# A change to a kernel

A Trainium2 kernel in Tile. Each change is traced through the code before it is run; then its result is given, and at the end why.

## The inputs

From the reference program:

~~~python
D_MODEL = 1024
BATCH = 1
SEQ = 256
DEPTH = 2
GRID_W = 64
CTX_LEN = 256
HEAD_DIM = 64
N_MIXERS = 4
GROUP_W = D_MODEL // N_MIXERS
HEADS = GROUP_W // HEAD_DIM
KV_HEADS_A = HEADS // 2
KV_HEADS_D = HEADS // 2
DIFF_DIM = HEAD_DIM // 2
WINDOW = 128
BLOCK_Q = 128
NA_ROWS = 8
NA_COLS = 16
ROPE_BASE = 10000.0
N_EXPERTS = 16
N_EXPERT_GROUPS = 4
EXPERTS_PER_GROUP = N_EXPERTS // N_EXPERT_GROUPS
TOP_K = 2
D_EXPERT = D_MODEL // 2
MOE_BLOCK = 256
ADA_CHUNKS = 6
EPS = 1e-6
NEG = -1e30
F32 = jnp.float32
COL_SIZES = (HEADS * HEAD_DIM, KV_HEADS_A * HEAD_DIM, KV_HEADS_A * HEAD_DIM,
             HEADS * HEAD_DIM, HEADS * HEAD_DIM, HEADS * HEAD_DIM,
             HEADS * 2 * DIFF_DIM, HEADS * 2 * DIFF_DIM, HEADS * HEAD_DIM,
             HEADS * HEAD_DIM, KV_HEADS_D * HEAD_DIM, KV_HEADS_D * HEAD_DIM)
D_IN = sum(COL_SIZES)
kernel_name = "hybrid_headgroup_diffusion_moe_trunk"
_drawn_inputs = setup_inputs
def setup_inputs(seed: int = 0) -> dict:
    key = jax.random.key(seed)
    ks = jax.random.split(key, 23)
    D = D_MODEL
    def nrm(k, shape, s):
        return jax.random.normal(k, shape, jnp.float32) * s
    def gain(k, shape):
        return 1.0 + 0.02 * jax.random.normal(k, shape, jnp.float32)
    return {
        "x": nrm(ks[0], (BATCH, SEQ, D), 1.0),
        "c": nrm(ks[1], (BATCH, D), 1.0),
        "ctx": nrm(ks[2], (BATCH, CTX_LEN, D), 1.0),
        "c_ctx": nrm(ks[3], (D,), 1.0),
        "ada_w": nrm(ks[4], (DEPTH, D, ADA_CHUNKS * D), 0.25 * D ** -0.5),
        "ada_b": nrm(ks[5], (DEPTH, ADA_CHUNKS * D), 0.02),
        "norm_mix_g": gain(ks[6], (DEPTH, D)),
        "norm_ffn_g": gain(ks[7], (DEPTH, D)),
        "w_in": nrm(ks[8], (DEPTH, D, D_IN), D ** -0.5),
        "qk_g_win": gain(ks[9], (DEPTH, 2, HEAD_DIM)),
        "qk_g_na": gain(ks[10], (DEPTH, 2, HEAD_DIM)),
        "qk_g_diff": gain(ks[11], (DEPTH, 2, DIFF_DIM)),
        "qk_g_gqa": gain(ks[12], (DEPTH, 2, HEAD_DIM)),
        "sink_win": nrm(ks[13], (DEPTH, HEADS), 0.5),
        "rpb_na": nrm(ks[14], (DEPTH, HEADS, 2 * NA_ROWS - 1, 2 * NA_COLS - 1), 0.1),
        "lambda_diff": nrm(ks[15], (DEPTH, 4, DIFF_DIM), 0.1),
        "out_gain": gain(ks[16], (DEPTH, D)),
        "w_out": nrm(ks[17], (DEPTH, D, D), D ** -0.5),
        "router_w": nrm(ks[18], (D, N_EXPERTS), D ** -0.5),
        "router_b": nrm(ks[19], (N_EXPERTS,), 0.01),
        "w_gate": nrm(ks[20], (DEPTH, N_EXPERTS, D, D_EXPERT), D ** -0.5),
        "w_up": nrm(ks[21], (DEPTH, N_EXPERTS, D, D_EXPERT), D ** -0.5),
        "w_down": nrm(ks[22], (DEPTH, N_EXPERTS, D_EXPERT, D), D_EXPERT ** -0.5),
    }
def setup_inputs(seed=0):
    import zlib
    import numpy as np
    out = dict(_drawn_inputs(seed))
    spreads = {}
    factors = {'norm_mix_g': 5.553,
     'norm_ffn_g': 3.436,
     'qk_g_win': 8.0,
     'qk_g_na': 8.0,
     'qk_g_diff': 8.0,
     'qk_g_gqa': 8.0,
     'sink_win': 8.0,
     'rpb_na': 6.792,
     'lambda_diff': 4.655,
     'out_gain': 8.0}
    for name, (base, spread) in spreads.items():
        noise = np.random.default_rng([zlib.crc32(name.encode()), seed]).standard_normal(out[name].shape)
        drawn = base * np.exp(spread * noise) if base else spread * noise
        out[name] = __import__('jax').numpy.asarray(drawn.astype(out[name].dtype))
    for name, factor in factors.items():
        out[name] = (out[name] * factor).astype(out[name].dtype)
    return out
~~~

## The kernel

This version passes the check below. Parts that the changes do not touch are left out, as marked.

~~~python
import math
from contextlib import ExitStack, nullcontext
import numpy as np
import concourse.bass as bass
import concourse.tile as tile
from concourse import mybir
from concourse.ap import dram_disjoint_views
from concourse.masks import make_identity
F32 = mybir.dt.float32
F32R = mybir.dt.float32r
F16 = mybir.dt.float16
BF16 = mybir.dt.bfloat16
# ... lines 13 to 16 left out
D = 1024
L = 2
# ... lines 19 to 21 left out
NE = 16
# ... lines 23 to 36 left out
GROUPS = ("C", "B", "A", "D")
CHUNKS = dict(A=("Aq", "Akv"), B=("Bq", "Bk", "Bv"), C=("Cq", "Ck", "Cv"), D=("Dq", "Dkv"))
ADAN = (0, 3, 5, 5, 4, 4, 5, 5, 4, 5)
CH = dict(Aq=0, Akv=256, Bq=512, Bk=768, Bv=1024, Cq=1280, Ck=1536, Cv=1792, Dq=2048, Dkv=2304)
YC = dict(A=0, B=2, C=4, D=6)
def body(tc, a, dbg=None):
    nc = tc.nc
    ctx = ExitStack()
    V, S, G, PE = nc.vector, nc.scalar, nc.gpsimd, nc.tensor
    def pool(name, bufs=1, space=None, stack=None, side=None):
        kw = {} if space is None else dict(space=space)
        if side is not None:
# ... lines 49 to 75 left out
    def add_ring(pl, tag, order):
        rings[tag] = pl
        for i in range(len(order)):
            pl.tile([128, 2048], F32, name=f"w{tag}{i}", bufs=1)
        slots_free.extend((tag, i) for i in order)
# ... lines 81 to 90 left out
    def stream(out, in_):
        with tc.issue_after(state["dma"]) if state["dma"] is not None else nullcontext():
# ... lines 93 to 106 left out
    def next_w(nm):
        if not issued:
            pump()
        n, tag, t = issued.pop(0)
        assert n == nm, (n, nm)
        used.append(tag)
        return t
    def done_w(n=1):
        for _ in range(n):
            slots_free.append(used.pop(0))
        pump()
    ada_q = []
    def jobs_ada(n):
        for _ in range(n):
            l, cg, k = ada_q.pop(0)
            jobs.append((f"ada{l}{cg}", 2048, a["ada_w"][l, 128 * k:128 * k + 128, 2048 * cg:2048 * cg + 2048]))
    for l in range(L):
# ... lines 124 to 127 left out
    order = [nm for g in GROUPS for nm in CHUNKS[g]]
    def job_in(l, nm):
        jobs.append((f"in{l}{nm}", 256, a["w_in"][l, :, CH[nm]:CH[nm] + 256]))
    for l in range(L):
        if l == 0:
            job_in(0, order[0])
# ... lines 134 to 137 left out
        for i, nm in enumerate(order):
# ... lines 139 to 145 left out
        for e in range(NE + 1):
            for hk in range(2):
                for nm in ("w_gate", "w_up"):
                    if e < NE:
# ... lines 150 to 171 left out
    X = {}
    def load_X(p, src, ts, dma):
        xx = p.tile([128, len(ts), D], F32, name=f"x{ts[0]}")
        for i, t in enumerate(ts):
            X[t] = xx[:, i]
            dma(X[t], src[128 * t:128 * t + 128])
# ... lines 178 to 243 left out
    modT = [const.tile([128, 2, 32], F32, name=f"modT{l}") for l in range(L)]
    amd = dram.tile([32, 512], F32, name="amd")
    acur = {}
    def ada_step(scr):
# ... lines 248 to 255 left out
        w = next_w(f"ada{l}{cg}")
# ... lines 257 to 259 left out
        done_w()
# ... lines 261 to 274 left out
    def ada_block(j, scr):
        pa = psum(("ada", "o")[j % 2])
        with tc.high_priority(200):
            for h in range(2):
                w = next_w(f"blk{j}")
# ... lines 280 to 282 left out
                done_w()
# ... lines 284 to 318 left out
    def lambdas(l):
# ... lines 320 to 323 left out
        V.tensor_reduce(lamt[:, 0:2], t, axis=AX.X, op=OP.add)
# ... lines 325 to 328 left out
    def stat(t, scr):
        ss = small.tile([128, 2], F32, name="ss")
        junk = scr.tile([128, 512], F32, name="z", bufs=2).bitcast(BF16)
        S.activation(junk, X[t], AF.Square, accum_out=ss[:, 0:1])
        rsqrt(ss[:, 1:2], ss[:, 0:1], D)
        return ss[:, 1:2]
    def make_hT(l, hTh, hTl, scr, ready):
        gs = small.tile([128, 2, 8], F32, name="gs", bufs=1)
        for s in range(2):
            xns = []
            for t in (2 * s, 2 * s + 1):
                ready(t)
                r = stat(t, scr)
                xn = scr.tile([128, D], F32, name="xn", bufs=4)
                V.tensor_scalar(xn, X[t], r, None, op0=OP.mult)
# ... lines 344 to 369 left out
    def split_w(nm, pl, tag, bufs):
        w = next_w(nm)
# ... lines 372 to 379 left out
        done_w()
        return wp
    def products(acc, hT, wp, t, ks, first=True, last=True):
        hh, hl = hT
# ... lines 384 to 388 left out
    def begin(hT, scr, ws):
        hTh, hTl = hT
        gs = small.tile([128, 2, 8], F32, name="gs", bufs=1)
        xns = []
        def norm(t):
            r = stat(t, scr)
            xn = scr.tile([128, D], F32, name="xn", bufs=4)
            V.tensor_scalar(xn, X[t], r, None, op0=OP.mult)
            xns.append(xn)
        nm = order[0]
        wp = split_w(f"in0{nm}", ws, "ws", 5)
        pp = [psum("mm") for _ in range(2)]
        accs = [pp[t // 2][:, 256 * (t % 2):256 * (t % 2) + 256] for t in range(4)]
        for kp in range(4):
# ... lines 403 to 423 left out
            for t in range(4):
                products(accs[t], hT, wp, t, range(2 * kp, 2 * kp + 2), t % 2 == 0, t % 2 == 1)
# ... lines 426 to 428 left out
    class Mixer:
# ... lines 430 to 434 left out
        def project(self, nm, tiles, done):
            l = self.l
            begun = self.begun.pop(nm, None)
            if begun is None:
                with prefer(l, -70, 0):
                    wp = split_w(f"in{l}{nm}", self.ws, "ws", 5)
            n = ADAN[order.index(nm)] if l == 0 else 0
            for i, t in enumerate(tiles):
                if begun is None:
                    acc = psum_x("mm", l, 3)[:, 0:256]
                    products(acc, self.hT, wp, t, range(8))
# ... lines 446 to 449 left out
                if later is not None:
                    self.pending.append(later)
                for _ in range(n * (i + 1) // len(tiles) - n * i // len(tiles)):
# ... lines 453 to 456 left out
        def heads(self, nm, g, nh, d, rope, isq, v=None):
# ... lines 458 to 464 left out
            dst = [self.st.tile([128, 4, nq], F32R, name=tag, bufs=self.nst[tag]) for _ in range(units // 4)]
            def done(t, acc):
# ... lines 467 to 471 left out
                V.tensor_reduce(ss[:, :nh], sq.rearrange("p (h d) -> p h d", d=d), axis=AX.X, op=OP.add)
                if v is not None:
# ... lines 474 to 548 left out
        def soft(self, s, t, k0, key, h, z, scale=-1.0):
# ... lines 550 to 561 left out
            V.tensor_reduce(nm[:, 0:1], s[:, k0:512], axis=AX.X, op=OP.min)
# ... lines 563 to 576 left out
        def attend(self, key, st):
# ... lines 578 to 586 left out
            for j in range(2):
                PTs = [self.sm.tile([128, 4, 256], F32, name="PT", bufs=self.nPT) for _ in range(2)]
# ... lines 589 to 652 left out
        def out_pass(self, keys, w, ts, gate, scr, eng):
            for t in ts:
                for h in range(2):
# ... lines 656 to 662 left out
                    x = X[t][:, 512 * h:512 * h + 512]
                    eng.tensor_add(x, x, z)
                yield t
    h2d = [dram.tile([512 - 256 * l, D], F32, name=f"h2d{l}") for l in range(L)]
    yd = [dram.tile([1024 - 512 * l, D], F32, name=f"yd{l}") for l in range(L)]
    x1d = dram.tile([256, D], F32, name="x1d")
    class Moe:
        order = staticmethod(pinned)
        def __init__(self, l, tiles, pers, scr):
            self.l, self.tiles, self.scr = l, tiles, scr
            nt = self.nt = len(tiles)
            CAP = self.CAP = CAPS[l]
            self.tiles_m = 4 if CAP > 64 else 2
            self.posm = pers.tile([128, nt, NE], F32, name="posm")
# ... lines 677 to 699 left out
        def persistent(self, pers):
            nt, CAP = self.nt, self.CAP
            self.wts = pers.tile([128, nt, 2], F32, name="wts")
            self.idx_g = pers.tile([CAP, NE], I32, name="idxg")
            self.idx64 = pers.tile([128, NE], I32, name="idx64")
            self.idx32 = pers.tile([128, NE], I32, name="idx32") if CAP > 64 else None
            self.idv = pers.tile([128, nt, NE, 2], F16, name="idv")
            self.isl = pers.tile([128, 2, 2, NE], F32, name="isl")
            self.ydv = dram_disjoint_views(yd[self.l][:, :], 2 * NE)
            self.gb, self.sb = {}, {}
            l, scr = self.l, self.scr
            nfg = scr.tile([128, D], F32, name="h2", bufs=3)
            nc.scalar.dma_start(nfg, bass.AP(tensor=a["norm_ffn_g"].tensor, offset=a["norm_ffn_g"].offset + l * D,
                                             ap=[[0, 128], [1, D]]))
            for s in range(2):
                gb = self.gb[s] = scr.tile([128, D], F32, name=f"gb{s}")
                sb = self.sb[s] = scr.tile([128, D], F32, name=f"sb{s}")
# ... lines 717 to 719 left out
        def keep(self, i, t, r, ex):
            h2 = self.scr.tile([128, D], F32, name="h2", bufs=3)
            nc.scalar.activation(h2, X[t], AF.Copy, scale=r)
# ... lines 723 to 725 left out
        def token_tile(self, t):
# ... lines 727 to 730 left out
            for hk in range(2):
                pt = psum("tr").rearrange("p (q n) -> p q n", n=128)
                for k in range(4):
                    PE.transpose(pt[:, k], X[t][:, 512 * hk + 128 * k:512 * hk + 128 * k + 128], ident)
# ... lines 735 to 747 left out
        def route(self):
# ... lines 749 to 756 left out
            def rank(src, g, nm):
# ... lines 758 to 762 left out
                V.tensor_reduce(rk, d, axis=AX.X, op=OP.add)
# ... lines 764 to 768 left out
            V.tensor_reduce(gsc, sel4, axis=AX.X, op=OP.add)
# ... lines 770 to 778 left out
            if self.late is not None:
# ... lines 780 to 788 left out
        def tables(self, oh, M, pp):
# ... lines 790 to 797 left out
            def rest():
                V.tensor_mul(wv, oh, score.unsqueeze(1).to_broadcast([128, 2, nt, 16]))
                V.tensor_reduce(w2, wv, axis=AX.X, op=OP.add)
                V.tensor_add(wsum, w2[:, 0], w2[:, 1])
                V.reciprocal(wsum, wsum)
                V.tensor_mul(self.wts.rearrange("p t k -> p k t"), w2, wsum.unsqueeze(1).to_broadcast([128, 2, nt]))
                V.tensor_reduce(self.mx[:, 0:1], pp[:, n16:n16 + 16], axis=AX.X, op=OP.max)
                V.tensor_copy(self.mxi, self.mx[0:1, 0:1])
            self.rest = rest
        def slot_batch(self, e0, n, bank="o"):
# ... lines 808 to 816 left out
            def spread():
                pr = psum("S")
                self.order(PE.matmul(pr[:, 0:n], lhsT=C["rep64"][:CAP], rhs=dd[:CAP, :n], start=True, stop=True))
                V.tensor_scalar(self.idx64[:, c4], pr[:, 0:n], 2.0, C["half"][:, 0:1], op0=OP.mult, op1=OP.add)
                if CAP > 64:
                    self.order(PE.matmul(pr[:, 8:8 + n], lhsT=C["rep32"][:CAP], rhs=dd[:CAP, :n], start=True, stop=True))
# ... lines 823 to 827 left out
        def start(self):
            spread = self.slot_batch(0, 2)
            self.gsl = []
            for i in range(2):
                gt = t4k.tile([128, D], F32, name="t4k", bufs=4)
# ... lines 833 to 835 left out
            spread()
            self.slot_batch(2, 2, "S")()
        def slots(self, n, pos_ap, idv_ap, p_i, scr):
            nt = self.nt
            for i in range(nt):
                o_ = scr.tile([128, 128], F16, name="ohs", bufs=16)
                V.tensor_scalar(o_[:, :n], iot1[:, :n], pos_ap(i), None, op0=OP.is_equal)
                self.order(PE.matmul(p_i, lhsT=o_[:, :n], rhs=idv_ap(i), start=i == 0, stop=i == nt - 1))
        def gather(self, gt, ix):
            G.indirect_dma_start(out=gt, out_offset=None, in_=h2d[self.l][:, :],
                                 in_offset=bass.IndirectOffsetOnAxis(ap=ix, axis=0),
                                 bounds_check=128 * self.nt - 1, oob_is_err=False)
        def scatter(self, ix, y, parts, view=None):
            yo = yd[self.l] if view is None else self.ydv[view]
            G.indirect_dma_start(out=yo.rearrange("r (h n) -> (r h) n", h=parts),
                                 out_offset=bass.IndirectOffsetOnAxis(ap=ix, axis=0),
                                 in_=y, in_offset=None, bounds_check=256 * self.nt * parts - 1, oob_is_err=False)
        def to_xT(self, gt, n):
            xT = self.p2.tile([128, 8, 128], F32, name="xT", bufs=2)[:, :, :n]
            for hk in range(2):
                pt = psum("tr").rearrange("p (q n) -> p q n", n=128)
                for k in range(4):
                    self.order(PE.transpose(pt[:, k, :n], gt[:n, 512 * hk + 128 * k:512 * hk + 128 * k + 128], ident[:n, :n]))
                evac(xT[:, 4 * hk:4 * hk + 4], pt[:, :, :n], every=2)
            return xT
        def tokens(self, e):
            xT = self.to_xT(self.gsl[e % 2], self.CAP)
            if e + 2 < NE:
                self.gather(self.gsl[e % 2][:self.CAP], self.idx_g[:, e + 2:e + 3])
            return xT
        def first(self, e, between=None):
            l, CAP = self.l, self.CAP
            xT = self.xt.pop(e)
            pa = psum("mm")
            pb = psum(("ada", "o")[e % 2]) if CAP > 64 else None
            for hk in range(2):
                w = [next_w(f"e{l}"), next_w(f"e{l}")]
                for k in range(4):
                    for c in range(self.tiles_m):
                        m = 128 // self.tiles_m
                        t = c % (64 // m)
                        self.order(PE.matmul(pa[m * c:m * c + m], lhsT=xT[:, 4 * hk + k, m * t:m * t + m],
                                             rhs=w[m * c // 64][:, k], start=hk == 0 and k == 0, stop=hk == 1 and k == 3))
                if CAP > 64:
                    for k in range(4):
                        for c in range(4):
                            self.order(PE.matmul(pb[32 * c:32 * c + 32, 0:256], lhsT=xT[:, 4 * hk + k, 64:96],
                                                 rhs=w[c // 2][:, k, 256 * (c % 2):256 * (c % 2) + 256],
                                                 start=hk == 0 and k == 0, stop=hk == 1 and k == 3))
                done_w(2)
                if hk == 0 and between is not None:
                    between()
            return pa, pb
        def tk(self):
            t = t4k.tile([128, D], F32, name="t4k", bufs=4)
            self.sg2 = t[64:128, 0:256]
            return t[0:64, 0:512], t[0:64, 512:1024]
        def wide(self):
            t = t4k.tile([128, D], F32, name="t4k", bufs=4)
            return t[:, 0:512], t[:, 512:1024]
        def hidden(self, pa, pb):
            p2 = self.p2
            sg, h = self.tk()
            S.activation(sg, pa[0:64], AF.Silu)
            V.tensor_mul(h, sg, pa[64:128])
            pt = psum("tr").rearrange("p (q n) -> p q n", n=64)
            n = 4
            for k in range(4):
                self.order(PE.transpose(pt[:, k], h[:, 128 * k:128 * k + 128], ident[0:64, 0:64]))
            if pb is not None:
                h2 = p2.tile([64, 256], F32, name="hh2", bufs=2)
                S.activation(self.sg2, pb[0:64, 0:256], AF.Silu)
                V.tensor_mul(h2, self.sg2, pb[64:128, 0:256])
                for k in range(2):
                    self.order(PE.transpose(pt[:, 4 + k], h2[:, 128 * k:128 * k + 128], ident[0:64, 0:64]))
                n = 6
            hT = p2.tile([128, 8 if self.CAP > 64 else 4, 64], F32, name="hT", bufs=2 if self.CAP > 64 else 1)
            S.activation(hT[:, :n], pt[:, :n], AF.Copy)
            self.hT = hT
        def second(self, e):
# ... lines 916 to 923 stand in the diff
                        m = 128 // self.tiles_m
# ... lines 925 to 938 stand in the diff
            for i, h in ((0, slice(0, 512)), (1, slice(512, 768)))[:2 if self.CAP > 64 else 1]:
                S.activation(g[:, h], self.g5[1][:, h], AF.Copy, scale=self.isl[:, i, 1, e:e + 1])
                V.scalar_tensor_tensor(g[:, h], self.g5[0][:, h], self.isl[:, i, 0, e:e + 1], g[:, h],
                                       op0=OP.mult, op1=OP.add)
            return g
        def store(self, e, py, py2):
            p2 = self.p2
            g = self.gates(e)
            y = p2.tile([128, 512], F32, name="y", bufs=2)
            V.tensor_mul(y, py, g[:, 0:512])
            self.scatter(self.idx64[:, e:e + 1], y, 2, 2 * e)
            if py2 is not None:
                y2 = p2.tile([128, 256], F32, name="y2", bufs=2)
                V.tensor_mul(y2, py2[:, 0:256], g[:, 512:768])
                self.scatter(self.idx32[:, e:e + 1], y2, 4, 2 * e + 1)
        def experts(self, p2):
            self.p2, self.xt = p2, {}
            self.start()
            self.fetch(0)
# ... lines 958 to 963 stand in the diff
            return self.slot_batch(e + 4, 4, "S") if e % 4 == 0 and e + 4 < NE else None
        def fetch(self, e):
            if e < NE:
                self.xt[e] = self.tokens(e)
        def next(self, e, p):
            def between():
                self.hidden(*p)
                spread = self.later_slots(e)
                self.fetch(e + 2)
                if spread is not None:
                    spread()
                self.rows_back()
            if e + 1 < NE:
                return self.first(e + 1, between)
            self.hidden(*p)
        def rows_back(self):
            pass
        def overflow(self):
            l, nt, CAP, p2 = self.l, self.nt, self.CAP, self.p2
            state["dma"] = None
            v = nc.values_load(self.mxi[:1, :1], min_val=0, max_val=512)
            with tc.If(v > CAP):
                ecol = p2.tile([128, 1], F32, name="ecol")
                V.memset(ecol, 0.0)
                with tc.For_i(0, NE, 1) as ei:
                    eq = p2.tile([128, 16], F32, name="eq")
                    V.tensor_scalar(eq, iot[:, 0:16], ecol, None, op0=OP.is_equal)
                    V.tensor_scalar(ecol, ecol, 1.0, None, op0=OP.add)
                    pe_ = p2.tile([128, nt, 16], F32, name="pe_")
                    eqb = eq.unsqueeze(1).to_broadcast([128, nt, 16])
                    V.tensor_mul(pe_, self.posm, eqb)
                    pos = p2.tile([128, nt], F32, name="pos")
                    V.tensor_reduce(pos, pe_, axis=AX.X, op=OP.add)
                    idc = p2.tile([128, nt, 2], F16, name="idc")
                    for k in range(2):
                        V.tensor_mul(pe_, self.idv[:, :, :, k], eqb)
                        idf = p2.tile([128, nt], F32, name="idf")
                        V.tensor_reduce(idf, pe_, axis=AX.X, op=OP.add)
                        V.tensor_copy(idc[:, :, k], idf)
                    for b in range(-(-(128 * nt - CAP) // 128)):
                        posb = p2.tile([128, nt], F32, name="posb")
                        V.tensor_scalar(posb, pos, -float(CAP + 128 * b), None, op0=OP.add)
                        pi = psum("o")
                        self.slots(128, lambda i: posb[:, i:i + 1], lambda i: idc[:, i], pi[:, 0:2], p2)
                        ix = p2.tile([128, 2], I32, name="ix")
                        V.tensor_add(ix, pi[:, 0:2], C["offs"])
                        self.gather(self.gsl[0], ix[:, 0:1])
                        y = self.general(ei, self.to_xT(self.gsl[0], 128))
                        for c in range(2):
                            h = slice(512 * c, 512 * c + 512)
                            z = p2.tile([128, 512], F32, name="y", bufs=2)
                            for s, op in enumerate((OP.is_lt, OP.is_ge)):
                                ms = p2.tile([128, 1], F32, name="ms")
                                V.tensor_scalar(ms, ix[:, 1:2], 512.0, None, op0=op)
                                g = p2.tile([128, 512], F32, name="wk", bufs=2)
                                r = mod_row(l, s, 5) + c
                                nc.sync.dma_start(g, amd[r:r + 1].to_broadcast([128, 512]))
                                if s:
                                    V.scalar_tensor_tensor(z, g, ms, z, op0=OP.mult, op1=OP.add)
                                else:
                                    V.tensor_scalar(z, g, ms, None, op0=OP.mult)
                            V.tensor_mul(y[:, h], y[:, h], z)
                        self.scatter(ix[:, 1:2], y, 1)
        def general(self, ei, xT):
            l, p2 = self.l, self.p2
            pgs = []
            for nm in ("w_gate", "w_up"):
                pg = psum("mm")
                for k in range(8):
                    wk = p2.tile([128, 1, 512], F32, name="wk", bufs=2)
                    nc.sync.dma_start(wk, a[nm][l, bass.ds(ei, 1), 128 * k:128 * k + 128].rearrange("e p n -> p e n"))
                    PE.matmul(pg, lhsT=xT[:, k], rhs=wk[:, 0], start=k == 0, stop=k == 7)
                pgs.append(pg)
            sg, h = self.wide()
            S.activation(sg, pgs[0], AF.Silu)
            V.tensor_mul(h, sg, pgs[1])
# ... lines 1040 to 1046 stand in the diff
                py = psum("S")
                for f in range(4):
                    wk = p2.tile([128, 1, 512], F32, name="wk", bufs=2)
                    nc.sync.dma_start(wk, a["w_down"][l, bass.ds(ei, 1), 128 * f:128 * f + 128,
                                                      512 * hf:512 * hf + 512].rearrange("e p n -> p e n"))
                    PE.matmul(py, lhsT=hT[:, f], rhs=wk[:, 0], start=f == 0, stop=f == 3)
# ... lines 1053 to 1065 stand in the diff
            self.tw = self.twp[:, :, 0:3 * NE].rearrange("p t (e x) -> p t e x", x=3)
            self.wsum = pers.tile([128, self.nt], F32, name="wsum")
            self.h2s = {}
        def keep(self, i, t, r, ex):
            hi, lo = self.h2s[i] = [t4k.tile([128, D], F32R, name="t4k", bufs=4) for _ in range(2)]
            def late():
                V.scalar_tensor_tensor(lo, X[t], r, hi.bitcast(F32), op0=OP.mult, op1=OP.subtract)
            with tc.issue_after(ex):
                S.activation(hi, X[t], AF.Copy, scale=r)
            self.late = late
            if i < self.nt - 1:
                late()
        def modulated(self, xT, px, d):
            sc, sh = self.gs[:, 0, d:d + 1], modT[self.l][:, 0, 16 + d:17 + d]
            if d % 2:
                V.tensor_scalar(xT, px, sc, sh, op0=OP.mult, op1=OP.add)
            else:
                S.activation(xT, px, AF.Identity, bias=sh, scale=sc)
        def tables(self, oh, M, pp):
            nt, scr, tw = self.nt, self.scr, self.tw
            n16 = 16 * nt
            wsum = self.wsum
            for t in range(nt):
                G.tensor_scalar(tw[:, t, :, 0], iot[:, 0:16], 0.0, C["tok"][:, t:t + 1], op0=OP.mult, op1=OP.add)
            G.tensor_copy(self.twp[:, :, 3 * NE:], tw[:, :, 0, 0:1])
            ms = scr2[:, 0, 0:nt, 0:NE]
            V.tensor_mul(ms, M, self.score)
            V.tensor_reduce(self.mx[:, 0:1], pp[:, n16:n16 + 16], axis=AX.X, op=OP.max)
            def rest():
                V.tensor_reduce(wsum, ms, axis=AX.X, op=OP.add)
                V.reciprocal(wsum, wsum)
                V.tensor_mul(ms, ms, wsum.unsqueeze(2).to_broadcast([128, nt, 16]))
                V.tensor_copy(tw[:, :, :, 1], ms)
                V.tensor_sub(tw[:, :, :, 2], ms, tw[:, :, :, 1].bitcast(F32))
                V.tensor_copy(self.mxi, self.mx[0:1, 0:1])
            self.rest = rest
        def onehot(self, e0):
            p2, nt, n = self.p2, self.nt, 4
            self.OH = []
            for t in range(nt):
                o = p2.tile([128, n, 2, 64], F32R, name=f"OH{t}")
                V.tensor_tensor(o, iot1[:, 0:64].unsqueeze(1).unsqueeze(1).to_broadcast([128, n, 2, 64]),
                                self.posm[:, t, e0:e0 + n].unsqueeze(2).unsqueeze(3).to_broadcast([128, n, 2, 64]),
                                op=OP.is_equal)
                self.OH.append(o)
        def batch(self, e0):
            p2, nt, n, OH = self.p2, self.nt, 4, self.OH
            xT = p2.tile([128, 8, 64 * n], F32, name="xTb")
            for dp in range(4):
                px = psum(("tr", "mm")[dp % 2]).rearrange("p (d n) -> p d n", d=2)
                for j in range(2):
                    d = 2 * dp + j
                    for i in range(2 * nt):
                        self.order(PE.matmul(px[:, j].rearrange("p (e x) -> p e x", x=64),
                                             lhsT=self.h2s[i % nt][i // nt][:, 128 * d:128 * d + 128],
                                             rhs=OH[i % nt][:, :, 0], start=i == 0, stop=i == 2 * nt - 1))
                for j in range(2):
                    self.modulated(xT[:, 2 * dp + j], px[:, j], 2 * dp + j)
            for e in range(n):
                self.xt[e0 + e] = xT[:, :, 64 * e:64 * e + 64]
        def weights(self, e0):
            p2, nt, n, OH = self.p2, self.nt, 4, self.OH
            pw = psum("S")
            for e in range(n):
                for t in range(nt):
                    self.order(PE.matmul(pw[:, 8 * e:8 * e + 4], lhsT=OH[t][:, e].rearrange("p c x -> p (c x)"),
                                         rhs=self.twp[:, t, 3 * (e0 + e):3 * (e0 + e) + 4], start=t == 0, stop=t == nt - 1))
            sw = p2.tile([128, n, 3], F32, name="sw", bufs=2)
            pv = pw[:, 0:8 * n].rearrange("p (e x) -> p e x", x=8)
            V.tensor_copy(sw[:, :, 0:1], pv[:, :, 0:1])
            V.tensor_reduce(sw[:, :, 1:2], pv[:, :, 1:3], axis=AX.X, op=OP.add)
            V.tensor_scalar(sw[:, :, 2:3], sw[:, :, 0:1], -128.0, None, op0=OP.add)
            for e in range(n):
                self.sw[e0 + e] = sw[:, e]
        def fetch(self, e):
            pass
        def later_slots(self, e):
            pass
        def tk(self):
            return self.sgh[64:128], self.sgh[0:64]
        def wide(self):
            t = self.p2.tile([128, D], F32, name="sgh")
            return t[:, 0:512], t[:, 512:1024]
        def store(self, e, py, py2):
# ... lines 1150 to 1161 left out
            def add():
                for t in range(nt):
                    for c in range(2):
                        self.order(PE.matmul(self.acc[t, c], lhsT=oT[:, t], rhs=ys[:, c], start=False, stop=e == NE - 1))
# ... lines 1166 to 1169 left out
        def experts(self, p2):
# ... lines 1171 to 1178 left out
            for (t, c), acc in self.acc.items():
                self.order(PE.matmul(acc, lhsT=ident, rhs=X[t][:, 512 * c:512 * c + 512], start=True, stop=False))
            self.rest()
            self.weights(0)
            add_tile("x", xx.rearrange("p t n -> p (t n)"))
            for e in range(NE):
                more = e % 4 == 2 and e + 2 < NE
# ... lines 1186 to 1193 left out
        def finish(self, p2):
            self.p2 = p2
            x = slot([y for y in slots_free if y[0] == "a"][0])
            for t in range(self.nt):
                X[t] = x[:, D * t:D * t + D]
                for c in range(2):
                    h = slice(512 * c, 512 * c + 512)
                    if c:
                        V.tensor_copy(X[t][:, h], self.acc[t, c])
                    else:
                        S.activation(X[t][:, h], self.acc[t, c], AF.Copy)
            self.overflow()
            for t in range(self.nt):
                (nc.sync, nc.scalar)[t].dma_start(a["out"][128 * t:128 * t + 128], X[t])
        def overflow(self):
# ... lines 1209 to 1211 left out
            with tc.If(v > CAP):
                ecol = p2.tile([128, 1], F32, name="ecol")
                V.memset(ecol, 0.0)
                with tc.For_i(0, NE, 1) as ei:
# ... lines 1216 to 1222 left out
                    V.tensor_reduce(pos[:, :, 0], pe_, axis=AX.X, op=OP.add)
                    V.tensor_add(pe_, self.tw[:, :, :, 1].bitcast(F32), self.tw[:, :, :, 2].bitcast(F32))
                    V.tensor_mul(pe_, pe_, eqb)
                    V.tensor_reduce(pos[:, :, 1], pe_, axis=AX.X, op=OP.add)
                    for b in range(-(-(128 * nt - CAP) // 128)):
# ... lines 1228 to 1242 left out
                        for t in range(nt):
# ... lines 1244 to 1248 left out
                            for c in range(2):
# ... lines 1250 to 1257 left out
                                V.tensor_add(X[t][:, h], X[t][:, h], z)
# ... lines 1259 to 1262 left out
    for l in range(L):
        need_ctx = l < L - 1
        tiles = list(range(4)) if need_ctx else [0, 1]
# ... lines 1266 to 1269 left out
        hp = pool(f"hT{l}", stack=stP, side=P)
        hT = [hp.tile([128, 8, 512], F32R, name=f"hT{i}") for i in range(2)]
        ws = pool(f"ws{l}", stack=stP, side=P)
        stg = pool(f"stg{l}", stack=stP, side=P)
        with ExitStack() as st4:
            hs = pool(f"hs{l}", stack=st4, side=P)
            begun = {}
            if l == 0:
                load_X(hs, a["xc"], range(4), nc.scalar.dma_start)
                begun = begin(hT, hs, ws)
            else:
                make_hT(l, *hT, hs, lambda t: moe.combine(t, fin))
        if l == 0:
            C.update(late_consts())
        else:
            stM.close()
            stX.close()
            add_ring(pool("ringd", side=Q), "d", range(ND))
        lam_init = lambdas(l)
        tables(l, GROUPS[0])
        m = Mixer(l, need_ctx, lam_init)
        m.hT, m.ada, m.begun = hT, ap_, begun
        m.ws, m.stg = ws, stg
        m.st = pool(f"st{l}", stack=stQ, side=Q)
        m.sm = pool(f"sm{l}", stack=stQ, side=Q)
        m.nst = dict(st=5) if need_ctx else dict(st=3, stq=3)
        m.nPT = 3 if need_ctx else 2
        for g, g1 in zip(GROUPS, GROUPS[1:]):
            m.chunks(g)
            with tc.issue_after(state["pow"]):
                tables(l, g1)
            for st in range(2 if need_ctx else 1):
                m.attend(g, st)
        g = GROUPS[-1]
        m.chunks(g)
        stP.close()
        dma = stream if NC[l] else nc.scalar.dma_start
        stX = ExitStack()
        xx = load_X(pool(f"X{l}", stack=stX, side=P), a["xc"] if l == 0 else x1d, tiles, dma)
        pers = pool(f"pers{l}", stack=stX, side=P)
        ring_c = pool(f"ringc{l}", stack=stX, side=P)
        stR = ExitStack()
        scr = pool(f"op{l}", stack=stR, side=P)
        gate = {}
        for s in range(len(tiles) // 2):
            gate[s] = scr.tile([128, D], F32, name=f"gate{s}") if need_ctx else t4k.tile([128, D], F32, name="t4k", bufs=4)
            bcast(gate[s], l, s, 2, dma)
        add_ring(ring_c, "c", range(NC[l]))
        moe = (Moe if l < L - 1 else MoeOnChip)(l, tiles, pers, scr)
        for st in range(2 if need_ctx else 1):
            m.attend(g, st)
        stQ.close()
        stB = ExitStack()
        add_ring(pool(f"ringb{l}", stack=stB, side=Q), "b", NB[l])
        w = {k: next_w(f"out{l}{k}") for k in GROUPS[:-1]}
        for _ in m.out_pass(GROUPS[:-1], w, tiles, gate, scr, G):
            pass
        done_w(3)
        w = {g: next_w(f"out{l}{g}")}
        for t in m.out_pass((g,), w, tiles, gate, scr, V):
            moe.token_tile(t)
        done_w()
        moe.route()
        if l < L - 1:
            moe.rest()
        stR.close()
        if l == L - 1:
            add_tile("t", tab)
        stM = ExitStack()
        p2 = pool(f"moe{l}", stack=stM, side=P)
        if l < L - 1:
            moe.g5 = {}
            for s in range(len(tiles) // 2):
                g = moe.g5[s] = p2.tile([128, 768], F32, name=f"g5{s}")
                r = mod_row(l, s, 5)
                for c in range(4):
                    if c < 2:
                        nc.sync.dma_start(g[64 * c:64 * c + 64, 0:512], amd[r + c:r + c + 1].to_broadcast([64, 512]))
                    nc.sync.dma_start(g[32 * c:32 * c + 32, 512:768],
                                        amd[r + c // 2:r + c // 2 + 1, 256 * (c % 2):256 * (c % 2) + 256].to_broadcast([32, 256]))
        else:
            moe.gate = p2.tile([128, 512], F32, name="gh")
            for c in range(2):
                r = mod_row(l, 0, 5) + c
# ... lines 1354 to 1361 stand in the diff
        if l == L - 1:
            moe.finish(pool("ov", side=Q))
        if l < L - 1:
            fin = pool(f"fin{l}", stack=stM, side=P)
    stM.close()
    stX.close()
    ctx.close()
def _rope_tables():
    p = np.arange(256)
    row, col = (p // 64).astype(np.float32), (p % 64).astype(np.float32)
    def table(h):
        half = h // 2
        inv = (np.float32(10000.0) ** (-np.arange(half, dtype=np.float32) / np.float32(half))).astype(np.float32)
        cs, sn = [], []
        for pos in (row, col):
            ang = (pos[:, None] * inv).astype(np.float32).astype(np.float64)
            c, s = np.cos(ang), np.sin(ang)
            cs += [c, c]
            sn += [-s, s]
        return np.concatenate(cs + sn, axis=1).astype(np.float32)
    t64, t32 = table(32), table(16)
    return np.concatenate([t64, t32], axis=1)
def _constants():
    cn = np.zeros((128, CNN), np.float32)
    r = _rope_tables()
    cn[:, 0:192], cn[:, 192:384] = r[:128], r[128:]
    qc = np.arange(128) % 64
    cs = np.clip(qc - 8, 0, 48)
    kc = np.arange(64)
    ok = (kc[None] >= cs[:, None]) & (kc[None] < cs[:, None] + 16)
    cn[:, 384:448] = np.where(ok, 0.0, 1e30)
    return cn
def _layout(i):
    g = {k: np.asarray(v) for k, v in i.items()}
    o = {}
    o["xc"] = np.concatenate([g["x"][0], g["ctx"][0]], axis=0)
    pk = np.zeros((128, PKN), np.float32)
    def put(nm, v):
        pk[:, PK[nm][0]:PK[nm][0] + v.shape[1]] = v
    put("c", np.stack([g["c"][0], g["c_ctx"]], 1).reshape(8, 128, 2).transpose(1, 0, 2).reshape(128, 16))
    for nm, src in (("nmg", "norm_mix_g"), ("nfg", "norm_ffn_g")):
        put(nm, g[src].reshape(2, 8, 128).transpose(2, 0, 1).reshape(128, 16))
    perm = _perm()
    put("og", g["out_gain"][:, perm].reshape(2, 8, 128).transpose(2, 0, 1).reshape(128, 16))
    put("ab", g["ada_b"][0, :2048].reshape(16, 128).T)
    put("rw", g["router_w"].reshape(8, 128, 16).transpose(1, 0, 2).reshape(128, 128))
    o["pk"] = pk
    rows = np.zeros((RWN,), np.float32)
    for l in range(2):
        rows[448 * l:448 * l + 448] = np.concatenate([
            g["qk_g_win"][l].ravel(), g["qk_g_gqa"][l].ravel(), g["qk_g_diff"][l].ravel(), g["qk_g_na"][l].ravel()])
    rows[896:904] = g["sink_win"].ravel()
    rows[904:920] = g["router_b"]
    rows[920:1176] = g["lambda_diff"].ravel()
    o["rows"] = rows
    o["cn"] = _constants()
    p = np.arange(128)
    qc = p % 64
    kc = np.arange(64)
    dc = np.clip(kc[None] - qc[:, None] + 15, 0, 30)
    t = np.zeros((2, 128, 2, 4, 4, 64), np.float32)
    rpb = g["rpb_na"]
    for i in range(2):
        for half in range(2):
            qr = 2 * i + half
            pp = slice(64 * half, 64 * half + 64)
            for kr in range(4):
                t[:, pp, i, :, kr, :] = rpb[:, :, kr - qr + 7, :][:, :, dc[pp]].transpose(0, 2, 1, 3)
    o["rpbt"] = t.reshape(2, 128, 2, 4, 256)
    o["w_out"] = np.ascontiguousarray(g["w_out"][:, perm])
    for nm in ("ada_w", "ada_b", "w_in", "w_gate", "w_up", "w_down", "norm_ffn_g"):
        o[nm] = g[nm]
    return {k: np.ascontiguousarray(v) for k, v in o.items()}
def _perm():
    idx = []
    for c in range(8):
        base = (c // 2) * 256
        j = c % 2
        for p in range(128):
            hh, d = p // 64, p % 64
# ... lines 1442 to 1445 left out
def kernel(**inputs):
# ... lines 1447 to 1456 left out
    args["out"] = nc.dram_tensor("out_0_dram", (SEQ, D), F32, kind="ExternalOutput").ap()
# ... lines 1458 to 1460 left out
    return r.results[0]["out_0_dram"].reshape(1, SEQ, D)
~~~

## The check

Each version is built for the chip and then run in the instruction-level simulator with its race detector on. The run must end, and the outputs must be finite and agree with the reference within bounds. A version can fail by a data race, a semaphore race, a deadlock, NaN or inf, wrong values, a read of memory that it has not written, or a refusal by the build. The simulator fills memory that was never written with NaN and refuses most reads of bytes that still belong to an earlier tile. Tile gives a tile its slot at its first write; tiles of one tag take their slots in the order in which the code first writes them, while other ready work may be reordered; a deadlock over slots is found when the kernel is built. The race detector takes semaphore waits and drains, with what follows from them, as order. Queue order serves between TensorE's matmuls and transposes, except in the row-tile case below; on another engine it does not order a compute instruction's write after an earlier compute instruction's read, whatever the distance. It also counts as data races, when nothing orders them, two engines on one PSUM bank and 32-partition quadrant, reads included; two matmuls from different row tiles of one tiling mode into one bank and quadrant; and two Pool instructions in which different Q7 cores both read or both write the same 16 partitions, the cores being counted from each operand's start partition. A wait on an engine's compute instruction covers its earlier compute instructions. Most reads of SBUF or PSUM bytes last written under another tensor's name are refused, padding included.

## Change 1, to the kernel above

~~~diff
--- before.py
+++ after.py
@@ -916,8 +916,7 @@
             l, hT = self.l, self.hT
             py = psum("S")
             py2 = psum("S") if self.CAP > 64 else None
-            for hf in range(2):
-                wd = next_w(f"e{l}")
+            def main(hf, wd):
                 for g in range(2):
                     f = 2 * hf + g
                     for c in range(self.tiles_m):
@@ -925,14 +924,26 @@
                         t, h = c % (64 // m), 512 * (m * c // 64)
                         self.order(PE.matmul(py[m * c:m * c + m], lhsT=hT[:, f, m * t:m * t + m], rhs=wd[:, g, h:h + 512],
                                              start=f == 0, stop=f == 3))
-                if py2 is not None:
-                    for g in range(2):
-                        f = 2 * hf + g
-                        for c in range(4):
-                            self.order(PE.matmul(py2[32 * c:32 * c + 32, 0:256],
-                                                 lhsT=hT[:, 4 + f % 2, 32 * (f // 2):32 * (f // 2) + 32],
-                                                 rhs=wd[:, g, 256 * c:256 * c + 256], start=f == 0, stop=f == 3))
-                done_w()
+            def rest(hf, wd):
+                for g in range(2):
+                    f = 2 * hf + g
+                    for c in range(4):
+                        self.order(PE.matmul(py2[32 * c:32 * c + 32, 0:256],
+                                             lhsT=hT[:, 4 + f % 2, 32 * (f // 2):32 * (f // 2) + 32],
+                                             rhs=wd[:, g, 256 * c:256 * c + 256], start=f == 0, stop=f == 3))
+            if py2 is not None and e == NE - 1:
+                wd = [next_w(f"e{l}") for _ in range(2)]
+                for part in (main, rest):
+                    for hf in range(2):
+                        part(hf, wd[hf])
+                done_w(2)
+            else:
+                for hf in range(2):
+                    wd = next_w(f"e{l}")
+                    main(hf, wd)
+                    if py2 is not None:
+                        rest(hf, wd)
+                    done_w()
             self.store(e, py, py2)
         def gates(self, e):
             g = self.p2.tile([128, 768], F32, name="gsel", bufs=2)
@@ -958,6 +969,8 @@
             p = self.first(0, lambda: self.fetch(1))
             for e in range(NE):
                 q = self.next(e, p)
+                if e == NE - 1:
+                    self.overflow()
                 self.second(e)
                 p = q
         def later_slots(self, e):
@@ -1040,7 +1053,7 @@
             pt = psum("tr").rearrange("p (q n) -> p q n", n=128)
             for k in range(4):
                 PE.transpose(pt[:, k], h[:, 128 * k:128 * k + 128], ident)
-            hT = p2.tile([128, 4, 128], F32, name="hT", bufs=2)
+            hT = p2.tile([128, 4, 128], F32, name="hTg")
             S.activation(hT, pt, AF.Copy)
             y = p2.tile([128, D], F32, name="yo")
             for hf in range(2):
@@ -1053,13 +1066,13 @@
                 V.tensor_copy(y[:, 512 * hf:512 * hf + 512], py)
             return y
         def combine(self, t, scr):
-            yy = scr.tile([128, 2, D], F32, name="yy", bufs=3)
+            yy = scr.tile([128, 2, D], F32, name="yy", bufs=4)
             for k in range(2):
                 stream(yy[:, k], yd[self.l][256 * t + k:256 * t + 256:2])
             for k in range(2):
                 V.scalar_tensor_tensor(X[t], yy[:, k], self.wts[:, t, k:k + 1], X[t], op0=OP.mult, op1=OP.add)
             if t < 2:
-                nc.sync.dma_start(x1d[128 * t:128 * t + 128], X[t])
+                nc.scalar.dma_start(x1d[128 * t:128 * t + 128], X[t])
     class MoeOnChip(Moe):
         def persistent(self, pers):
             self.twp = pers.tile([128, self.nt, 3 * NE + 1], F32R, name="tw")
@@ -1354,8 +1367,6 @@
                 nc.scalar.dma_start(moe.gate[64 * c:64 * c + 64], amd[r:r + 1].to_broadcast([64, 512]))
         with ExitStack() as stE:
             moe.experts(pool(f"moee{l}", stack=stE, side=P))
-            if l < L - 1:
-                moe.overflow()
         drop_ring("c")
         drop_ring("b")
         stB.close()
~~~

### Trace

1. The diff, hunk by hunk.
   - `second`: the loop body becomes `main(hf, wd)`, which writes `py`, and `rest(hf, wd)`, which writes `py2`. For e == 15 with `py2`, both weight tiles are taken, then main 0, main 1, rest 0, rest 1, `done_w(2)`. Otherwise the old order is kept.
   - `Moe.experts`: `self.overflow()` is called between `next(15, p)` and `second(15)`.
   - `general`: `hT`, tag "hT" with 2 buffers, becomes tag "hTg" with 1.
   - `combine`: "yy" goes from 3 to 4 buffers; the `x1d` store moves to the scalar queue.
   - Main loop: the old call of `moe.overflow()` after `experts` is removed.

2. `second` for e < 15, or with `py2` None. Each trip takes `wd`, runs main, optionally rest, then `done_w()`. That is the old order exactly. MoeOnChip always lands here if its CAP is at most 64; if larger, its e == 15 takes the new branch, which serves just as well.

3. `second` for e = 15. `main(0)` covers f = 0, 1 and `main(1)` covers f = 2, 3, with `start=f == 0` and `stop=f == 3` on `py`. `rest` does the same on `py2`. Can one group's start clear the other's bits? The Trainium skill states that a first matmul clears its whole bank on the quadrants written. `py` and `py2` are separate PSUM tiles, and two live tiles never share a bank; the previous version had both open together too. Within `py`, column tile c starts at partition 32c, a quadrant of its own, and f = 0 comes first for each c. The sums have the same terms in the same f order.

4. Weight queue. Could two `next_w` calls starve? `first(15)` already ends with `done_w(2)` after holding two tiles at once, so the rings hold at least two slots. `second(14)` returns its tiles before `second(15)` begins, so `used` is empty and every slot is either issued or free. Names are consecutive "e0" as before. `done_w(2)` appends the same two slots in the same order and then pumps. The body of `pump` is left out. Hazard with the rings dropped afterwards: the frees still precede `drop_ring("c")`, in the same order.

5. The moved overflow: which live tiles cross the `tc.If`? After `next(15)` only `hidden(*p)` has run, so `self.hT` for expert 15 is written and will be read after the If.
   - Would `general` take its slot? With CAP > 64, `hidden` uses tag "hT", 2 buffers: experts 14 and 15. Had `general` kept tag "hT", each pass of the b loop would ask for one: one buffer is held by expert 15 until after the If, leaving one rotating. The new tag "hTg" avoids the tag entirely. Its one buffer is written by `S.activation(hT, pt, AF.Copy)` and read by the `py` matmuls of the same call, so the next call's write waits only on those. No cycle.
   - PSUM: `pa`, "mm", and `pb`, `("ada", "o")[15 % 2]` = "o", were last read by `hidden` before the If. The overflow's "o", "tr", "mm" and "S" tiles are each consumed inside. `py` and `py2` of expert 15 are created and first written after the If, so they hold no bank during it. Expert 14's are read by `store(14)`, traced earlier.
   - t4k, 4 buffers: `gsl[0]` holds one, and `gsl[1]` was last read by `tokens(15)`; `tk()` of expert 15 is finished with in `hidden`; `wide()` takes a free one.

6. `gsl[0]` is overwritten by the overflow's gather. Is expert 14's data still wanted? `fetch(e + 2)` runs in `between`, so `tokens(14)` ran in the trip e = 12 and `tokens(15)` in e = 13. `first(14)` and `first(15)` then used `xt`. In trip 14, `fetch(16)` does nothing, by `if e < NE`. Both gather buffers are spent before the overflow. Tag "xT", 2 buffers, has both entries popped and read by `first(14)` and `first(15)`.

7. Tag "y", 2 buffers. Inside the loop `z` takes it; after the If, `store(15)` takes it again. `z` is last read by `V.tensor_mul(y[:, h], y[:, h], z)` inside, so its release does not depend on expert 15. "gsel", "y2" and "hh2" are not used in the overflow. `g5`, `isl`, `idx64` and `idx32` are not written there either.

8. DRAM order in `yd`. Previously all view scatters preceded the base-name scatter; now views 30 and 31 follow it. Do they hit the same rows? The overflow picks positions above CAP through `pos` minus `CAP + 128 * b`, and expert 15's tables cover the first CAP only: different rows, so either order leaves the same contents. Ordering between a view and its base was already needed in the other direction (store before overflow, store before `combine`), and Tile tracks write-after-write. Whether the helper's tracking is symmetric is not printed; the control-flow block also stands as one unit.

9. Ordering state. `overflow` sets `state["dma"] = None` before the If; the next `stream` comes from `done_w(2)`, after it, so no edge runs from before the block. For PE, `slots` and `to_xT` call `self.order` inside the loop, and now `second(15)` calls it after. `pinned` is left out. The old version already pinned into the loop and used `self.order` after it in layer 1, though a reset in between cannot be ruled out.

10. Does `values_load` have its data? `mxi` is written in `rest`, called by `moe.rest()` before `experts`. `ecol`, `idv` and `posm` are also ready.

11. MoeOnChip. Its own `experts` and `overflow` override these, and `finish` calls its overflow; the main loop's removed call was guarded by `l < L - 1`. In pool "ov", `general` now needs 2 KiB for "hTg" instead of 4 KiB for "hT".

12. `combine`. "yy" is 2 × 1024 × 4 = 8 KiB per buffer, so `fin` grows from 24 to 32 KiB. Pool "moee" grows by 2 KiB. `fin` opens after `moee` and `ringb` are closed. Ring sizes and the "ws" shapes are left out, so no total can be formed; this stays an open risk. For `x1d`, an ACT-issued DMA is legal; it reads `X[t]` after both VectorE updates and writes a tracked tile that `load_X` reads later, so Tile's completion wait covers it.

13. Weighing. No printed line gives a fault. The riskiest new access is expert 15's read of `self.hT` after the control-flow block; the tag "hTg" closes it. The leftover risks are space for 8 KiB more in `fin`, and scheduling edges out of the loop through the unseen `pinned`. The forecast is a pass.

Verdict before the run: it passes the check (chance of passing: 77 in 100).

### Result

The version passed the check. It also gave the right result on a Trainium2 chip.

## Why change 1 passed

A near version deadlocked:

~~~text
DeadlockException: Deadlock detected!
Tile wa0_8038 (needed by I-8039, InstDMACopy from kernel.py::93) is waiting for a slot of tag 'wa0' (without tag= or offset=, a tile's tag is its name) of pool 'ring' (bufs=1); all of that tag's slots are held by wa0_7101.
Tile hT_7499 (needed by I-7377, BassTileConditionalBlock from kernel.py::998) is waiting for a slot of tag 'hT' (without tag= or offset=, a tile's tag is its name) of pool 'moee0' (bufs=2); only 1 of that tag's slots is held (by hT_7361), but this control-flow block can't start until as many are free as its body uses.
[cut]
~~~

From that version to this one:

~~~diff
--- before.py
+++ after.py
@@ -1054,5 +1054,5 @@
             for k in range(4):
                 PE.transpose(pt[:, k], h[:, 128 * k:128 * k + 128], ident)
-            hT = p2.tile([128, 4, 128], F32, name="hT", bufs=2)
+            hT = p2.tile([128, 4, 128], F32, name="hTg")
             S.activation(hT, pt, AF.Copy)
             y = p2.tile([128, D], F32, name="yo")
~~~

The change could most easily have broken at expert 15's `hT`. `hidden` writes it before the moved `self.overflow()`, and `second(15)` reads it afterwards, so it stays live across `with tc.If(v > CAP)`. `hT = p2.tile([128, 4, 128], F32, name="hTg")` keeps the block off that tag.

The near version differs only there, with `name="hT", bufs=2`. Its message says the block needing `hT_7499` "can't start until as many are free as its body uses", and that `hT_7361` holds one of the two slots of pool 'moee0'. `hT_7361` is likely expert 15's tile. `general` runs once per `b`: CAP is not printed, but `idx_g` is `[CAP, NE]`, so it is at most 128, and `range(-(-(128 * nt - CAP) // 128))` with nt = 4 gives at least three calls. The body therefore wants both slots. One is released only by `second(15)`, behind the block. The 'wa0' DMA line is likely the same stall seen from the weight ring.

The rule comes from the message. In the earlier kernel `moe.overflow()` followed `experts`, so `second(15)` had already read its `hT`. The deadlock is found at build, so the near version never reaches a chip.

The trace in hindsight. Step 5 decided it: it found that `self.hT` crosses the If and that "hTg" avoids the tag. One claim there is false: "one buffer is held by expert 15 until after the If, leaving one rotating". One free slot does not let the block run: the message requires as many free as the body uses, which is two. The step so understated what the rename prevents.

The recounted figures hold: views 30 and 31, "yy" from 24 to 32 KiB, 2 KiB more in "moee". Steps 9 and 12 left `pinned` and the space total open on left-out lines; the clean build and check settle both. Step 8's doubt about view-to-base tracking is not settled by the pass or by the chip result: nothing printed shows that the block behind `with tc.If(v > CAP)` ran.

To carry over. When a Tile conditional block is moved ahead of a tile's last read, check each tag that the block's body also allocates: as the message puts it, the block can't start until as many slots are free as its body uses, so a tile held across it that the body itself does not use needs a tag of its own or spare slots.
